# A change to a kernel

A Trainium2 kernel in raw Bass. Each change is traced through the code before it is run; then its result is given, and at the end why.

## The inputs

From the reference program:

~~~python
D_MODEL = 2048
BATCH = 1
SEQ = 512
DEPTH = 2
DEC_BATCH = 8
DEC_SEQ = 8
PAST_LEN = 2048
PAGE_SIZE = 128
N_MIXERS = 2
NORM_EPS = 1e-6
DA_HEAD_DIM = 128
DA_V_DIM = 2 * DA_HEAD_DIM
DA_HEADS = D_MODEL // DA_V_DIM
DA_QK_WIDTH = DA_HEADS * 2 * DA_HEAD_DIM
DA_WIDTH = DA_HEADS * DA_V_DIM
DA_LAYER_INDEX = 1
LAMBDA_INIT = 0.8 - 0.6 * math.exp(-0.3 * (DA_LAYER_INDEX - 1))
Q_BLOCK = 128
RET_HEADS = 8
RET_K_DIM = D_MODEL // RET_HEADS
RET_V_DIM = 2 * RET_K_DIM
RET_QK_WIDTH = RET_HEADS * RET_K_DIM
RET_WIDTH = RET_HEADS * RET_V_DIM
RET_CHUNK = 128
ROPE_BASE = 10000.0
kernel_name = 'hybrid_diffattn_retention_step'
_drawn_inputs = setup_inputs
def setup_inputs(seed: int = 0) -> dict:
    key = jax.random.key(seed)
    ks = jax.random.split(key, 20)
    f = jnp.float32
    n_pages = PAST_LEN // PAGE_SIZE
    n_used = DEC_BATCH * n_pages
    n_phys = n_used + (n_used + 3) // 4
    in_attn = 2 * DA_QK_WIDTH + 2 * DA_WIDTH
    in_ret = 2 * RET_QK_WIDTH + 2 * RET_WIDTH
    def gain(k, n):
        return 1.0 + 0.05 * jax.random.normal(k, (n,), f)
    page_table = jax.random.permutation(ks[5], n_phys)[:n_used].reshape(DEC_BATCH, n_pages).astype(jnp.int32)
    return {
        'x_prompt': jax.random.normal(ks[0], (BATCH, SEQ, D_MODEL), f),
        'x_sample': jax.random.normal(ks[1], (DEC_BATCH, DEC_SEQ, D_MODEL), f),
        'cache_k': jax.random.normal(ks[2], (n_phys, PAGE_SIZE, DA_HEADS, 2 * DA_HEAD_DIM), f),
        'cache_v': jax.random.normal(ks[3], (n_phys, PAGE_SIZE, DA_HEADS, DA_V_DIM), f),
        'page_table': page_table,
        'state_ret': 0.5 * jax.random.normal(ks[4], (DEC_BATCH, RET_HEADS, RET_K_DIM, RET_V_DIM), f),
        'norm_pre_attn': gain(ks[6], D_MODEL),
        'w_in_attn': jax.random.normal(ks[7], (D_MODEL, in_attn), f) * D_MODEL ** -0.5,
        'lambda_q1': 0.1 * jax.random.normal(ks[8], (DA_HEAD_DIM,), f),
        'lambda_k1': 0.1 * jax.random.normal(ks[9], (DA_HEAD_DIM,), f),
        'lambda_q2': 0.1 * jax.random.normal(ks[10], (DA_HEAD_DIM,), f),
        'lambda_k2': 0.1 * jax.random.normal(ks[11], (DA_HEAD_DIM,), f),
        'subln_w_attn': gain(ks[12], DA_V_DIM),
        'w_out_attn': jax.random.normal(ks[13], (DA_WIDTH, D_MODEL), f) * DA_WIDTH ** -0.5,
        'norm_post_attn': gain(ks[14], D_MODEL),
        'norm_pre_ret': gain(ks[15], D_MODEL),
        'w_in_ret': jax.random.normal(ks[16], (D_MODEL, in_ret), f) * D_MODEL ** -0.5,
        'w_out_ret': jax.random.normal(ks[17], (RET_WIDTH, D_MODEL), f) * RET_WIDTH ** -0.5,
        'norm_post_ret': gain(ks[18], D_MODEL),
    }
def setup_inputs(seed=0):
    import zlib
    import numpy as np
    out = dict(_drawn_inputs(seed))
    spreads = {}
    factors = {}
    for name, (base, spread) in spreads.items():
        noise = np.random.default_rng([zlib.crc32(name.encode()), seed]).standard_normal(out[name].shape)
        drawn = base * np.exp(spread * noise) if base else spread * noise
        out[name] = jnp.asarray(drawn.astype(out[name].dtype))
    for name, factor in factors.items():
        out[name] = (out[name] * factor).astype(out[name].dtype)
    return out
~~~

## The kernel

This version passes the check below. Parts that the changes do not touch are left out, as marked.

~~~python
import concourse.bass as bass
from concourse import mybir
from contextlib import ExitStack
import itertools
import math
import numpy as np
D = 2048
SEQ = 512
NB, NQ = 8, 8
SMP = NB * NQ
T = SEQ + SMP
HALF = T // 2
EARLY = 256
PAST, PAGE = 2048, 128
PAGES = PAST // PAGE
HEADS = 8
EPS = 1e-6
# ... lines 18 to 25 left out
KRING, VRING = 4, 8
GROUP = 4
NGROUP = PAGES // GROUP
BATCH = 4
NPICK = 2 * 8 + 2 + 2 * BATCH
HALF_SLOTS = 128
def shape_tables():
# ... lines 33 to 37 left out
    head, half, tok, quarter = r // 64, r // 32 % 2, r % 32 // BATCH, r % BATCH
# ... lines 39 to 77 left out
class Stage:
    def __init__(self, kind, /, **a):
        self.kind, self.a, self.upto = kind, a, {}
def adds(s):
# ... lines 82 to 94 left out
    if k == "evacuate":
        return {f"proj{a['cb']}_drained": 1}
# ... lines 97 to 108 left out
    table = {
# ... lines 110 to 117 left out
        "scores": {"full4": 1, "full5": 1, "drained4": 1, "drained5": 1, "max_ready": 1},
        "p_exp": {"exp_ready": 1}, "p_mix": {"p_ready": 1},
        "p_transpose": {"full4": 1, "drained4": 1},
        "pv": {"full5": 1, "drained5": 1, "o_var": 1, "o_rstd": 1},
        "o_norm": {"o_normed": 1},
        "o_transpose": {"full4": 1, "drained4": 1},
        "store_gated": {"gated_out": 16},
        "store_natural": {"natural_out": 16},
        "place_q": {"full4": 1, "drained4": 1},
        "page": {"k_turned": 1},
        "qk": {"qk_done": 1},
        "row_scores": {"s_drained": 1},
        "soft_new": {"full5": 1, "drained5": 1},
        "soft_max": {"rows_ready": 1},
        "soft_exp": {"e_rows": 1},
        "soft_norm": {"e_normed": 1},
        "e_new": {"full5": 1, "drained5": 1},
# ... lines 135 to 140 stand in the diff
        "rs_keys": {"full4": 1, "full5": 1, "drained4": 1, "drained5": 1, "qd_ready": 1},
        "pad_rows": {"padded_in": 128}, "rs_mask": {"kz_ready": 1},
        "ret_scores": {"full4": 1, "full5": 1, "drained4": 1, "drained5": 1},
        "ret_out": {"full6": 1, "drained6": 1},
        "ret_state": {"full4": 1, "full5": 1, "drained4": 1, "drained5": 1},
# ... lines 146 to 172 left out
    def __init__(self, stages, first=0):
# ... lines 174 to 178 left out
        self.chunks, self.tiles, self.at, self.drains = [], [], 0, {}
# ... lines 180 to 198 left out
    def tile(self):
        n, i, after, a = self.tiles[self.at]
        self.at += 1
        users = [self.drains[a["cb"], b] for b, _, _ in a["pieces"] if (a["cb"], b) in self.drains]
        self.last = Stage("project", drained=max(users, key=lambda u: u[0])[1] if users else None, **a)
        out = [self.last]
        if i == 2 and n + 1 < len(self.chunks):
            out += [Stage("split_w", slot=(n + 1) % 2)] + self.load(n + 3)
        for cb, kinds in after:
            out.append(Stage("evacuate", cb=cb, pieces=a["pieces"], **kinds))
            for b, _, _ in a["pieces"]:
                self.drains[cb, b] = (self.at, out[-1])
        return out
def project_step(out, proj, inserts):
    for i in range(32):
# ... lines 214 to 223 stand in the diff
    def __init__(self):
        self.pages = [(a, q, bl, p) for a in range(HEADS // 2) for q in range(2) for bl in range(BATCH) for p in range(PAGES)]
        self.values = [(a, q, bl, p) for a in range(HEADS // 2) for q in range(2) for bl in range(BATCH) for p in range(PAGES)]
        self.k_loads, self.v_loads = 0, 0
        self.page_of, self.qk_of, self.value_of, self.mix_of = {}, {}, {}, None
    def load_k(self):
# ... lines 230 to 234 left out
        return [Stage("load_k", n=n, pair=a, b=BATCH * q + bl, p=p, freed=self.page_of.get(n - KRING))]
    def load_v(self):
# ... lines 237 to 241 left out
        return [Stage("load_v", n=n, pair=a, b=BATCH * q + bl, p=p, freed=self.value_of.get((n - VRING) // GROUP))]
    def keys(self, h):
        at = {}
        def put(t, *s):
            at.setdefault(t, []).extend(s)
        slot = lambda n: page_slot(n // 2)
        placed = Stage("place_q", pair=h // 2, q=h % 2)
        put(4, placed)
        units = NGROUP * BATCH
        for u in range(units):
            for pp in range(GROUP):
                n = (h * units + u) * GROUP + pp
                page = Stage("page", n=n, u=u, pp=pp, freed=self.qk_of.get(h * units + u - 2))
                self.page_of[n] = page
                if pp == 0 and u:
# ... lines 257 to 263 stand in the diff
        return at
    def scores(self, h, u, placed):
        bl, kg = divmod(u, NGROUP)
        n = (h * NGROUP * BATCH + u) * GROUP
        qk = Stage("qk", u=u, bl=bl, kg=kg, placed=placed, turned=self.page_of[n + GROUP - 1])
        self.qk_of[h * NGROUP * BATCH + u] = qk
        return [qk] + ([Stage("row_scores", bl=bl)] if kg == NGROUP - 1 else [])
    def outputs(self, h):
        at = {}
# ... lines 273 to 286 stand in the diff
            for c in range(GROUP):
                put(t, *self.load_v())
# ... lines 289 to 297 stand in the diff
    for d in ds:
        for i, s in d.items():
            out.setdefault(i, []).extend(s)
    return out
def sample_slots(att, halves):
    at = {}
    for j, h in enumerate(halves):
        mine = {}
        if h is None:
            continue
        if h == 0:
            mine = merge(mine, {-10: [x for _ in range(KRING) for x in att.load_k()],
                                100: [x for _ in range(VRING) for x in att.load_v()]})
        if h % 2 == 0 and h < HEADS:
            mine = merge(mine, {10: [Stage("load_bias_sample", pair=h // 2)]})
        if 0 < h <= HEADS:
            mine = merge(mine, att.outputs(h - 1))
# ... lines 315 to 321 stand in the diff
    at = {}
    for qb in range(4):
# ... lines 324 to 332 stand in the diff
    for s, t, kind, hh in NATURAL_SLOTS:
        for j, slot in enumerate(t):
            at = merge(at, {slot: [Stage("natural", what=kind, hh=hh, j=j)]}, {slot + 2: [Stage("store_natural", what=kind, hh=hh, j=j)]})
    if pair:
# ... lines 337 to 345 stand in the diff
            at = merge(at, {t: [load_gated_attention(part)]}, {t + 10 + k: [split_gated_attention(part, 4 * part + k)] for k in range(4)})
    for x in at.values():
        for y in x:
            y.a.setdefault("g", pair)
    return at
def attention_pairs(att, proj):
    at, segments = {}, []
    for pair in range(HEADS // 2):
        at = merge(at, {2 * HALF_SLOTS * pair + t: x for t, x in attention_pair(att, pair).items()})
        out = []
        for t in range(2 * HALF_SLOTS * pair, 2 * HALF_SLOTS * (pair + 1)):
            out += at.pop(t, []) + proj.tile()
        segments.append(Segment(out, first=pair))
    return segments, {t - HEADS * HALF_SLOTS: x for t, x in at.items()}
def load_gated_attention(part, after=None):
    return Stage("load_x", part=part, kt=4 * part, row=4 * part, width=SEQ if part == 3 else T, layer=0, after=after)
def split_gated_attention(part, kt):
    return Stage("split_x", part=part, kt=kt, width=SEQ if part == 3 else T)
# ... lines 364 to 381 stand in the diff
    out.append(Stage("relay_loads"))
    loads = norm_loads(1)
    for n in range(64):
        out += proj.tile()
# ... lines 386 to 392 left out
def retention_work(h):
    at = {}
    def put(t, *s):
        at.setdefault(t, []).extend(s)
# ... lines 397 to 399 left out
    for which in range(2):
# ... lines 401 to 432 left out
def layer_one(proj):
    at = {}
    last = 192 * HEADS
    for h in range(HEADS):
        at = merge(at, {192 * h + t: x for t, x in retention_work(h).items()})
# ... lines 438 to 440 left out
        at = merge(at, {last - 23 + 8 * n: [load_x(n // 2, n % 2)]})
    for k in range(8):
        at = merge(at, {last - 14 + k // 4 * 8 + k % 4: [split_x(0, k)]})
    tiles = {t: t for t in range(last)}
    first = last
# ... lines 446 to 448 left out
        at = merge(at, {begin + 70 + 6 * k: [split_x(part, k)] for k in range(8)})
        if part > 1:
            at = merge(at, {begin + 2: [load_x(part, 0), load_x(part, 1)]})
    at = merge(at, {first + 3 * 128 + 2: [Stage("relay_loads")]},
               {first + 3 * 128 + 6 + 12 * i: [x] for i, x in enumerate(norm_loads(2))},
               norm_last(first + 3 * 128))
    out = []
    for t in range(first + 4 * 128 + 64):
        out += at.pop(t, [])
        if t in tiles:
            for x in proj.tile():
# ... lines 460 to 496 left out
    at = {3: lambda: n.square(2), 6: lambda: n.scale(2), 10: lambda: n.square(3), 14: lambda: n.transpose(2), 18: lambda: n.scale(3),
          22: lambda: n.square(4), 26: lambda: n.transpose(3), 34: lambda: n.scale(4), 42: lambda: n.transpose(4)}
# ... lines 499 to 508 left out
    at = {3: lambda: n.transpose(2), 4: lambda: n.square(3), 8: lambda: n.scale(3), 12: lambda: n.square(4), 20: lambda: n.transpose(3),
          24: lambda: n.scale(4), 36: lambda: n.transpose(4)}
# ... lines 511 to 514 left out
def norm_last(first):
    at = {first + 16 * s + 19: [Stage("y_sq", s=s, scaled=True)] for s in range(6)}
    squares = [[Stage("y_sq", s=s, lo=lo, hi=hi, scaled=True) for s in (6, 7)] for lo, hi in ((0, EARLY), (EARLY, T))]
    for n, t in enumerate((114, 130, 146)):
        at = merge(at, {first + t: [squares[n // 2][n % 2]]})
    early, late = squares[0][1], squares[1][1]
# ... lines 521 to 530 left out
    at = merge(at, {first + 135: [soon]}, {first + 139: turn(0, True, early, soon) + add(0, soon)},
               {first + 149: turn(1, True, early, sums[0]) + add(1, soon) + store(0)}, {first + 158: store(1)})
# ... lines 533 to 539 left out
def plan_projections():
    proj = Projections()
    xs = list(range(KT))
    rows = list(range(0, KT, CH))
    for pair in range(HEADS // 2):
# ... lines 545 to 571 left out
def plan():
    att = SampleAttention()
    pairs = HEADS // 2
    proj = plan_projections()
# ... lines 576 to 591 left out
def hybrid_step_kernel(nc, x_prompt, x_sample, cache_k, cache_v, page_table, state_ret, norm_pre_attn, w_in_attn,
# ... lines 593 to 596 left out
    ALU, ACT, AX = mybir.AluOpType, mybir.ActivationFunctionType, mybir.AxisListType
    MUL, ADD, SUB, MAX = ALU.mult, ALU.add, ALU.subtract, ALU.max
# ... lines 599 to 621 left out
    with ctx:
# ... lines 623 to 634 left out
        ident, ones = eye[:, 0:128], eye[:, 128:256]
        AREA = 31900
        area = sb("area", [128, AREA])
# ... lines 638 to 660 left out
        e_all, e_new = lay("e_all", [128, PAGES, 128]), lay("e_new", [SMP, 128])
# ... lines 662 to 669 left out
        oS, oQ = lay("oS", [128, 4, SMP]), lay("oQ", [128, 4, SMP])
        rsS = lay("rsS", [128, 128])
# ... lines 672 to 702 left out
        bank = [(low, high)[i // 4][:, i % 4, :] for i in range(8)]
        sem = {n: ctx.enter_context(nc.semaphore(n)) for n in sem_names}
# ... lines 705 to 726 left out
            def done(self, name):
                return self.after(self.stage, name)
            def before(self, name):
                return self.done(name) - self.own.get(name, 0)
# ... lines 731 to 733 left out
            def link(self, ins):
                self.n += 1
                ins.then_inc(self.sem, 1)
                self.eng.wait_ge(self.sem, self.n)
# ... lines 738 to 761 left out
        def _(sp):
# ... lines 763 to 794 left out
                    sp.wait_ge(sem["pv_done"], c.after(freed, "pv_done"))
# ... lines 796 to 808 left out
            def load_bias_prompt(g, head):
                sp.wait_ge(sem["drained5"], c.before("drained5"))
# ... lines 811 to 821 left out
            def load_x_tile(g, t, stage):
                R = TILES[t][1]
# ... lines 824 to 829 left out
            run(sp, c, dict(relay_area=all_done(sp, c), relay_loads=all_done(sp, c), load_w=load_w, load_x=load_gated, load_k=load_k, load_v=load_v, load_bias_sample=load_bias_sample,
                                  load_bias_prompt=load_bias_prompt, load_head=load_head, load_state=load_state,
                                  load_x_tile=load_x_tile, load_norm=load_norm, load_pages=load_pages, load_rope=load_rope, load_tables=load_tables))
        @block.tensor
        def _(pe):
# ... lines 835 to 839 left out
            def mm(out, a, b, start=True, stop=True):
                return nc.tensor.matmul(out, a, b, start=start, stop=stop, skip_group_check=True)
            def tr(out, a, n=128):
                return nc.tensor.matmul(out, a, ident[0:n, 0:n], start=True, stop=True, is_transpose=True, skip_group_check=True)
            def project(g, slot, k, cb, kt, opens, new_chunk, new_x, after_sums, pieces, start, stop, full, drained):
# ... lines 845 to 850 left out
                if opens and drained is not None:
                    pe.wait_ge(sem[f"proj{cb}_drained"], c.after(drained, f"proj{cb}_drained"))
# ... lines 853 to 859 left out
            def scores(g, hp, qb, head):
# ... lines 861 to 867 left out
            def free(n):
                pe.wait_ge(sem[f"drained{n}"], c.before(f"drained{n}"))
            def p_transpose(g, hp, qb, head):
# ... lines 871 to 874 left out
                last.then_inc(sem["full4"], 1)
            def pv(g, hp, qb, head):
                pe.wait_ge(sem["drained4"], c.before("drained4"))
# ... lines 878 to 881 left out
            def o_transpose(g, hp, qb, head):
# ... lines 883 to 886 left out
                last.then_inc(sem["full4"], 1)
# ... lines 888 to 898 left out
            def place_q(g, pair, q):
# ... lines 900 to 902 left out
                mine = qS[:, :, 32 * q:32 * q + 32].rearrange("p j (q s) -> p s j q", s=BATCH)
# ... lines 904 to 906 left out
                last.then_inc(sem["full4"], 1)
            def qk(g, u, bl, kg, placed, turned):
                pe.wait_ge(sem["k_turned"], c.after(turned, "k_turned"))
                pe.wait_ge(sem["drained4"], c.after(placed, "drained4"))
# ... lines 911 to 916 left out
            def soft_new(g, pair, q):
# ... lines 918 to 922 left out
            def e_transpose(g, n):
# ... lines 924 to 929 left out
            def e_new_(g):
                free(5)
                tr(bank[5][0:SMP, 0:128], sN[:]).then_inc(sem["full5"], 1)
            def value(g, m, bl, i, pair, turned):
                mine = lambda a: a.rearrange("k (m b) -> k m b", b=BATCH)[:, :, bl]
                if i == 0:
                    mine_turned = "drained%d" % (4 + bl % 2)
                    pe.wait_ge(sem[mine_turned], c.after(turned[bl], mine_turned))
                    pe.wait_ge(sem["pv_drained"], c.before("pv_drained"))
                pe.wait_ge(sem[f"v_in{m % 2}"], START[f"v_in{m % 2}"] + 16 * GROUP * (m // 2 + 1))
                for cc in range(GROUP):
                    rows = e_all[:, bl * NGROUP + i, :].rearrange("k (m a) -> k m a", a=4)[:, :, cc]
                    last = mm(bank[7][32 * cc:32 * cc + 32, :], rows, Vr[:, m % 2 * GROUP + cc, :],
                              start=i == 0, stop=i == NGROUP - 1 and cc > 0)
                if i == NGROUP - 1:
                    pe.wait_ge(sem["drained5"], c.after(turned[4], "drained5"))
                    last = mm(bank[7][0:32, :], mine(e_new[:]), vS[0:SMP, :], start=False)
                last.then_inc(sem["pv_done"], 1)
            def mix(g, b):
                pe.wait_ge(sem["pv_drained"], c.before("pv_drained"))
                free(5)
                for k in range(4):
                    h = k // 2
                    last = mm(bank[5][:, k * NQ:(k + 1) * NQ], oV[:, k * 128:(k + 1) * 128], picks[:, h * NQ:(h + 1) * NQ])
                last.then_inc(sem["full5"], 1)
# ... lines 955 to 961 stand in the diff
                for e in range(2):
                    last = mm(bank[4][0:SMP, 0:SMP], rkT[:, e, SEQ:T], rqT[:, e, SEQ:T], start=e == 0, stop=e == 1)
                last.then_inc(sem["full4"], 1)
                free(5)
                for e in range(2):
                    last = tr(bank[5][0:SMP, e * 128:(e + 1) * 128], rkT[:, e, SEQ:T])
                last.then_inc(sem["full5"], 1)
            def ret_scores(g, c_):
                lo = c_ * 128
                free(4)
                for e in range(2):
                    last = mm(bank[4][:, 0:128], rkT[:, e, lo:lo + 128], rqT[:, e, lo:lo + 128], start=e == 0, stop=e == 1)
                last.then_inc(sem["full4"], 1)
                free(5)
# ... lines 976 to 978 left out
            def ret_out(g, c_):
                for n in ("drained4", "drained5", "qd_ready", "drained7"):
# ... lines 981 to 987 left out
            def ret_state(g, c_):
                free(4)
                free(5)
                for e in range(2):
                    mm(bank[4 + e][:, :], kd[:, e * 128:(e + 1) * 128], rvn[:, c_, :]).then_inc(sem[f"full{4 + e}"], 1)
# ... lines 993 to 1002 left out
            def rs_state(g, g_, e):
# ... lines 1004 to 1006 left out
                for j in range(4):
                    rows = slice(32 * j, 32 * j + 32)
                    mm(bank[4 + j][:, :], kz[rows, g_, e * 128:(e + 1) * 128], rvz[rows, :]).then_inc(sem[f"full{4 + j}"], 1)
# ... lines 1010 to 1023 left out
            def y_group(g, tiles, after, freed):
# ... lines 1025 to 1029 left out
                for t in tiles:
                    R = TILES[t][1]
# ... lines 1032 to 1047 left out
            def y_tr(g, t, stage, wide, freed):
# ... lines 1049 to 1054 left out
                for part in range(2):
                    if freed is not None:
                        pe.wait_ge(sem["x_sum"], c.after(freed, "x_sum") - 1 + part)
                    for j in range(8 * part, 8 * part + 8):
                        last = mm(to[0:R, j // 4, (j % 4) * 128:(j % 4) * 128 + 128], yT[:, j, t * 128:t * 128 + R], post_diag[:, j, :])
                    last.then_inc(sem["y_full"], 1)
            def x_tr(g, t, in_low, after, freed):
# ... lines 1062 to 1067 left out
                    pe.wait_ge(sem["y_var"], c.before("y_var"))
                for b in range(4):
                    for j in range(4):
                        last = tr(to[:, b, j * 128:j * 128 + R], xn[0:R, t % 2, (4 * b + j) * 128:(4 * b + j + 1) * 128], R)
# ... lines 1072 to 1078 stand in the diff
        @block.scalar
        def _(act):
            c, o = Count(), Order(act, "act")
            def copy(out, in_, scale=1.0):
# ... lines 1083 to 1098 left out
            def split_s(g, kt, k):
                act.wait_ge(sem["gs_ready"], c.before("gs_ready"))
                copy(XH[:, kt, SEQ:T], oQ[:, k, :]).then_inc(sem["w_hi"], 1)
                act.wait_ge(sem["w_hi"], c.done("w_hi"))
            def evacuate(g, cb, kind, hh, pieces, layer=None):
# ... lines 1104 to 1107 left out
                act.wait_ge(sem[f"proj{cb}_drained"], c.before(f"proj{cb}_drained"))
                f, extra = ACT.Copy, None
                if kind == "g":
                    act.wait_ge(sem["drained4"], c.before("drained4"))
# ... lines 1112 to 1117 left out
                elif kind in ("q", "k"):
                    act.wait_ge(sem["carried"], c.before("carried"))
                    act.wait_ge(sem["full4"], c.before("full4"))
                    act.wait_ge(sem["full5"], c.before("full5"))
                    dst = (qT if kind == "q" else kT)[hh][:, cb, :]
                elif kind == "v":
                    act.wait_ge(sem["full4"], c.before("full4"))
# ... lines 1125 to 1132 left out
                else:
                    for n in ("drained4", "drained5", "rotated", "full7", "sp_out") if layer else ("carried", "natural_out"):
# ... lines 1135 to 1143 left out
                last.then_inc(sem[f"proj{cb}_drained"], 1)
                act.wait_ge(sem[f"proj{cb}_drained"], c.done(f"proj{cb}_drained"))
            def p_exp(g, hp, qb, head):
                n = (qb + 1) * 128
                act.wait_ge(sem["max_ready"], c.before("max_ready"))
                for cc in range(2):
                    ins = nc.scalar.activation(sc[:, cc, 0:n], sc[:, cc, 0:n], ACT.Exp, bias=pst[:, cc:cc + 1],
                                               accum_out=pst[:, 2 + cc:3 + cc])
                    if cc:
                        ins.then_inc(sem["exp_ready"], 1)
                    else:
                        o.link(ins)
            def p_transpose(g, hp, qb, head):
                n = (qb + 1) * 128
                act.wait_ge(sem["full4"], c.done("full4"))
                act.wait_ge(sem["full5"], c.before("full5"))
                copy(pT[:, 0:n], bank[4][:, 0:n]).then_inc(sem["drained4"], 1)
            def natural(g, what, hh, j):
# ... lines 1162 to 1171 left out
                if j < 2:
                    ins = copy(dst[:, at:at + 2, cols], bank[n][:, :].rearrange("p (a b) -> p a b", a=2))
                else:
                    ins = copy(dst[0:SMP, at, cols], bank[n][0:SMP, 0:256])
                ins.then_inc(sem[f"drained{n}"], 1)
            def store_natural(g, what, hh, j):
# ... lines 1178 to 1185 left out
                else:
                    act.dma_start(ds[:, col], src[0:SMP, at, :]).then_inc(sem["natural_out"], 16)
            def store_gated(g, hp, qb, head):
                act.wait_ge(sem["drained4"], c.before("drained4"))
# ... lines 1190 to 1197 left out
            def e_transpose(g, n):
                if n % 2 == 0:
                    act.wait_ge(sem["full4"], c.done("full4"))
                    copy(e_all[:, n * GROUP:(n + 1) * GROUP, :].rearrange("p a b -> p (a b)"), bank[4][:, :]).then_inc(sem["drained4"], 1)
            def o_copy(g, after, freed):
                act.wait_ge(sem["pv_done"], c.after(after, "pv_done"))
# ... lines 1204 to 1206 left out
            def store_sample(g, pair):
# ... lines 1208 to 1213 left out
                copy(kn_s[:], bank[5][0:SMP, 0:256]).then_inc(sem["drained5"], 1)
            def pad_rows(g):
                act.wait_ge(sem["drained5"], c.before("drained5"))
# ... lines 1217 to 1225 left out
                copy(kd[:], bank[5][:, 0:256], scale=hc[:, 386:387]).then_inc(sem["drained5"], 1)
# ... lines 1227 to 1240 left out
                act.wait_ge(sem["drained4"], c.before("drained4"))
                act.wait_ge(sem["drained5"], c.before("drained5"))
# ... lines 1243 to 1260 left out
            def x_sq(g, t, stage, after):
                R = TILES[t][1]
# ... lines 1263 to 1269 left out
            def x_scale(g, t, by, after, weighed, freed):
                if by == "act":
                    R = TILES[t][1]
# ... lines 1273 to 1281 left out
            def store_x(g, t, stage, after):
                R = TILES[t][1]
# ... lines 1284 to 1296 left out
        def _(dve):
            c, o = Count(), Order(dve, "dve")
            v = nc.vector
            def variance(ss, n):
                return v.tensor_scalar(ss, ss, 1.0 / n, EPS, MUL, ADD)
# ... lines 1302 to 1346 left out
            def scores(g, hp, qb, head):
# ... lines 1348 to 1353 left out
                for cc in range(2):
                    dve.wait_ge(sem[f"drained{4 + cc}"], c.done(f"drained{4 + cc}"))
                    ins = v.reduce_max(pst[:, cc:cc + 1], sc[:, cc, 0:n], AX.X, negate=True)
                    if cc:
                        ins.then_inc(sem["max_ready"], 1)
                    else:
                        o.link(ins)
            def p_mix(g, hp, qb, head):
# ... lines 1362 to 1366 left out
                v.scalar_tensor_tensor(out=sc[:, 0, 0:n], in0=sc[:, 1, 0:n], scalar=pst[:, 5:6], in1=sc[:, 0, 0:n],
                                       op0=MUL, op1=ADD).then_inc(sem["p_ready"], 1)
            def pv(g, hp, qb, head):
                dve.wait_ge(sem["p_ready"], c.before("p_ready"))
                dve.wait_ge(sem["full5"], c.done("full5"))
                v.tensor_copy(oP[:], bank[5][:, 0:256]).then_inc(sem["drained5"], 1)
                dve.wait_ge(sem["drained5"], c.done("drained5"))
                o.link(v.tensor_tensor_reduce(out=sc[:, 1, 0:256], in0=oP[:], in1=oP[:], scale=1.0, scalar=0.0, op0=MUL, op1=ADD,
                                              accum_out=pst[:, 6:7]))
                variance(pst[:, 6:7], 256).then_inc(sem["o_var"], 1)
            def o_norm(g, hp, qb, head):
                dve.wait_ge(sem["o_rstd"], c.before("o_rstd"))
                v.tensor_scalar(oP[:], oP[:], pst[:, 7:8], None, MUL).then_inc(sem["o_normed"], 1)
            def o_transpose(g, hp, qb, head):
                dve.wait_ge(sem["full4"], c.done("full4"))
# ... lines 1382 to 1384 left out
                for e in range(2):
                    ins = v.scalar_tensor_tensor(out=gP[:, e, :], in0=bank[4][:, e * 128:(e + 1) * 128], scalar=subln[:, e:e + 1],
                                                 in1=sg[:, e, qb * 128:(qb + 1) * 128], op0=MUL, op1=MUL)
                    if e:
                        ins.then_inc(sem["drained4"], 1)
                    else:
                        o.link(ins)
            def place_q(g, pair, q):
                dve.wait_ge(sem["qk_done"], c.before("qk_done"))
                dve.wait_ge(sem["full4"], c.done("full4"))
                for a in range(4):
                    rows = slice(32 * a, 32 * a + 32)
                    ins = v.tensor_copy(qrow[rows, :, a:32:4], bank[4][rows, :].rearrange("p (m q) -> p m q", q=NQ))
                    if a < 3:
                        o.link(ins)
                    else:
                        ins.then_inc(sem["drained4"], 1)
# ... lines 1402 to 1411 left out
            def row_scores(g, bl):
# ... lines 1413 to 1416 left out
                for kg in range(NGROUP):
                    part = slice(kg * 128, kg * 128 + 128)
                    ins = v.scalar_tensor_tensor(out=in_turn(sS[:, bl * 512 + kg * 128:bl * 512 + kg * 128 + 128]), in0=in_turn(dist_past[:, part]),
# ... lines 1420 to 1423 left out
                    else:
                        ins.then_inc(sem["s_drained"], 1)
                dve.wait_ge(sem["s_drained"], c.done("s_drained"))
                o.link(v.reduce_max(gmax[:, bl:bl + 1], sS[:, cols], AX.X))
            def soft_new(g, pair, q):
# ... lines 1429 to 1431 left out
                v.tensor_tensor(sN[:], bank[5][:, 0:SMP], pair_row[:, at:at + SMP], ADD).then_inc(sem["drained5"], 1)
                dve.wait_ge(sem["drained5"], c.done("drained5"))
# ... lines 1434 to 1447 left out
            def soft_norm(g):
# ... lines 1449 to 1457 left out
                for n in range(BATCH):
                    part = sS[:, n * 512:(n + 1) * 512]
                    ins = v.tensor_scalar(part, part, row_all[:, n:n + 1], None, MUL)
                    if n < BATCH - 1:
                        o.link(ins)
                    else:
                        ins.then_inc(sem["e_normed"], 1)
            def e_transpose(g, n):
# ... lines 1466 to 1468 left out
                                  ).then_inc(sem["drained5"], 1)
            def e_new_(g):
                dve.wait_ge(sem["full5"], c.done("full5"))
                v.tensor_copy(e_new[:], bank[5][0:SMP, 0:128]).then_inc(sem["drained5"], 1)
            def mix(g, b):
                dve.wait_ge(sem["full5"], c.done("full5"))
                v.tensor_copy(oS[:, :, b * NQ:(b + 1) * NQ], bank[5][:, 0:32].rearrange("p (k q) -> p k q", k=4)
                              ).then_inc(sem["drained5"], 1)
            def sample_sq(g):
                dve.wait_ge(sem["drained5"], c.before("drained5"))
# ... lines 1479 to 1489 stand in the diff
                    view = lambda a: a[:].rearrange("p (h e) q -> p h e q", h=2)[:, :, e, :]
                    ins = v.scalar_tensor_tensor(out=view(oQ), in0=view(oS), scalar=subln[:, e:e + 1], in1=view(sgS[pair % 2]),
                                                 op0=MUL, op1=MUL)
                    if e:
                        ins.then_inc(sem["gs_ready"], 1)
                    else:
                        o.link(ins)
            def carry(g, what):
                for n in ("proj0_drained", "proj1_drained", "drained4", "drained5", "qk_done", "full4", "full5", "pv_done"):
                    dve.wait_ge(sem[n], c.before(n))
                if what == "vg":
                    for hh in range(2):
                        o.link(v.tensor_copy(vS[0:SMP, hh * 256:hh * 256 + 256], vn[hh][0:SMP, 4, :]))
# ... lines 1503 to 1519 left out
            def rope_(g, which, part):
                dst, mine = (rqT, rkT)[which], raw[which]
                cos, sin = [rope[:, n * T:(n + 1) * T].rearrange("p (o t) -> p o t", o=1) for n in range(2)]
                if part == 0:
                    for n in ("proj0_drained", "proj1_drained", "full4", "full5"):
# ... lines 1525 to 1530 left out
                else:
                    v.tensor_tensor(dst[:], dst[:], rt[:], ADD).then_inc(sem["rotated"], 1)
                    dve.wait_ge(sem["rotated"], c.done("rotated"))
            def rs_keys(g):
# ... lines 1535 to 1539 left out
                for b_ in range(2):
                    mine = lambda a: a.rearrange("p e (j b i) -> p e j b i", b=2, i=NQ)[:, :, :, b_, :]
                    ins = v.tensor_tensor(qz[:, b_, :, :].rearrange("p e (j r) -> p e j r", r=32)[:, :, :, b_ * NQ:(b_ + 1) * NQ],
                                          mine(rqT[:, :, SEQ:T]),
                                          mine(hc[:, 256:320].rearrange("p (e n) -> p e n", e=1)).broadcast_to([128, 2, 4, NQ]), MUL)
                    if b_:
                        ins.then_inc(sem["qd_ready"], 1)
                    else:
                        o.link(ins)
                dve.wait_ge(sem["full4"], c.done("full4"))
                v.tensor_tensor(sTz[:].rearrange("p (j r) -> p j r", r=32)[:, :, 0:16], bank[4][0:SMP, 0:SMP].rearrange("p (j r) -> p j r", r=16),
                                hc[0:SMP, 320:384].rearrange("p (j r) -> p j r", r=16), MUL).then_inc(sem["drained4"], 1)
            def rs_mask(g):
# ... lines 1553 to 1555 left out
                for b_ in range(2):
                    ins = v.tensor_scalar(kz[:, b_, :], knz[:], hc[:, 384 + b_:385 + b_], None, MUL)
                    if b_:
                        ins.then_inc(sem["kz_ready"], 1)
                    else:
                        o.link(ins)
            def ret_scores(g, c_):
                dve.wait_ge(sem["full6"], c.before("full6"))
                dve.wait_ge(sem["full4"], c.done("full4"))
                v.tensor_tensor(sT[:], bank[4][:, 0:128], hc[:, 0:128], MUL).then_inc(sem["drained4"], 1)
            def ret_state(g, c_):
                dve.wait_ge(sem["full6"], c.before("full6"))
                dve.wait_ge(sem["sp_out"], c.before("sp_out"))
                for e in range(2):
                    dve.wait_ge(sem[f"drained{4 + e}"], c.before(f"drained{4 + e}"))
                    dve.wait_ge(sem[f"full{4 + e}"], c.done(f"full{4 + e}"))
                    if c_:
                        ins = v.scalar_tensor_tensor(out=Sp[:, e, :], in0=Sp[:, e, :], scalar=hc[:, 387:388], in1=bank[4 + e][:, :],
                                                     op0=MUL, op1=ADD)
                    else:
                        ins = v.tensor_copy(Sp[:, e, :], bank[4 + e][:, :])
                    ins.then_inc(sem[f"drained{4 + e}"], 1)
            def ret_rstd(g, t, n):
                dve.wait_ge(sem["drained6"], c.before("drained6"))
                variance(rst[:, t:t + n], 512).then_inc(sem["o_var"], 1)
# ... lines 1581 to 1583 left out
            def rs_state(g, g_, e):
                dve.wait_ge(sem["full6"], c.before("full6"))
                for j in range(4):
                    dve.wait_ge(sem[f"full{4 + j}"], c.done(f"full{4 + j}"))
                    mine = Sin[:, 2 * j + g_, e * 512:(e + 1) * 512]
# ... lines 1589 to 1605 left out
            def y_sq(g, s, lo=0, hi=T, scaled=False):
                dve.wait_ge(sem["y_sq"], c.done("y_sq"))
                if s:
                    o.link(v.tensor_tensor(yacc[:, lo:hi], yacc[:, lo:hi], ysq[:, 0, lo:hi], ADD))
                    v.tensor_tensor(yacc[:, lo:hi], yacc[:, lo:hi], ysq[:, 1, lo:hi], ADD).then_inc(sem["y_acc"], 1)
                else:
                    v.tensor_tensor(yacc[:], ysq[:, 0, :], ysq[:, 1, :], ADD).then_inc(sem["y_acc"], 1)
                dve.wait_ge(sem["y_acc"], c.done("y_acc"))
            def y_rstd(g):
# ... lines 1615 to 1617 left out
                v.tensor_scalar(yss[:, 0, 0:4], sums[:, 0:4], 1.0 / D, EPS, MUL, ADD).then_inc(sem["y_var"], 1)
            def y_group(g, tiles, after, freed):
# ... lines 1620 to 1624 left out
                v.tensor_scalar(yss[:, 0, lo:hi], sums[:, lo:hi], 1.0 / D, EPS, MUL, ADD).then_inc(sem["y_var"], 1)
            def y_sum(g, t, wide, turn, rstd, left):
# ... lines 1627 to 1629 left out
                for part in range(2):
                    dve.wait_ge(sem["y_full"], c.after(turn, "y_full") - 1 + part)
                    cols = slice(part * 1024, part * 1024 + 1024)
                    v.scalar_tensor_tensor(out=xt[0:R, t, cols], in0=src[0:R, 2 * part:2 * part + 2, :].rearrange("p a b -> p (a b)"),
                                           scalar=yss[0:R, 1, t:t + 1], in1=xt[0:R, t, cols], op0=MUL, op1=ADD).then_inc(sem["x_sum"], 1)
            def y_tr(g, t, stage, wide, freed):
# ... lines 1636 to 1638 left out
                for part in range(2):
                    dve.wait_ge(sem["y_full"], c.done("y_full") - 1 + part)
                    cols = slice(part * 1024, part * 1024 + 1024)
                    v.scalar_tensor_tensor(out=xt[0:R, t, cols], in0=src[0:R, 2 * part:2 * part + 2, :].rearrange("p a b -> p (a b)"),
                                           scalar=yss[0:R, 1, t:t + 1], in1=xt[0:R, t, cols], op0=MUL, op1=ADD).then_inc(sem["x_sum"], 1)
            def x_sq(g, t, stage, after):
                R = TILES[t][1]
                dve.wait_ge(sem["x_sq"], c.done("x_sq"))
                variance(xss[0:R, t, 0:1], D).then_inc(sem["x_var"], 1)
            def x_scale(g, t, by, after, weighed, freed):
                if by == "dve":
                    R = TILES[t][1]
# ... lines 1651 to 1659 left out
                    dve.wait_ge(sem["x_hi"], c.done("x_hi") - 3 + b)
                    to = (slice(None), slice(4 * b, 4 * b + 4), slice(t * 128, t * 128 + R))
                    last = v.tensor_tensor(XL[to], src[:, b, :].rearrange("p (a t) -> p a t", a=4)[:, :, 0:R], XH[to].bitcast(f32), SUB)
                last.then_inc(sem["x_lo"], 1)
# ... lines 1664 to 1670 stand in the diff
        @block.gpsimd
        def _(pool):
            c = Count()
            begin(pool, POOL_NAMES)
# ... lines 1675 to 1686 left out
            def rsqrt(out, a, name, R=128, n=1):
                nc.gpsimd.tensor_tensor(out, a, power[0:R, 0:n], ALU.pow).then_inc(sem[name], 1)
            def pv(g, hp, qb, head):
                pool.wait_ge(sem["o_var"], c.done("o_var"))
# ... lines 1691 to 1697 stand in the diff
            def y_rstd(g):
                pool.wait_ge(sem["y_var"], c.done("y_var"))
                rsqrt(yss[:, 1, 0:4], yss[:, 0, 0:4], "y_rstd", n=4)
                rsqrt(yss[0:SMP, 1, 4:5], yss[0:SMP, 0, 4:5], "y_rstd", R=SMP)
            def y_group(g, tiles, after, freed):
                pool.wait_ge(sem["y_var"], c.done("y_var"))
                lo, hi = tiles[0], min(tiles[-1], 3) + 1
                rsqrt(yss[:, 1, lo:hi], yss[:, 0, lo:hi], "y_rstd", n=hi - lo)
                if 4 in tiles:
                    rsqrt(yss[0:SMP, 1, 4:5], yss[0:SMP, 0, 4:5], "y_rstd", R=SMP)
            def x_sq(g, t, stage, after):
                R = TILES[t][1]
                pool.wait_ge(sem["x_var"], c.done("x_var"))
                rsqrt(xss[0:R, t, 1:2], xss[0:R, t, 0:1], "x_rstd", R)
            def x_weigh(g, t, after, freed):
                R = TILES[t][1]
# ... lines 1714 to 1743 left out
~~~

## The check

Each version is built for the chip and then run in the instruction-level simulator with its race detector on. The run must end, and the outputs must be finite and agree with the reference within bounds. A version can fail by a data race, a semaphore race, a deadlock, NaN or inf, wrong values, a read of memory that it has not written, or a refusal by the build. The simulator fills memory that was never written with NaN and refuses most reads of bytes that still belong to an earlier tile.

## Change 1, to the kernel above

~~~diff
--- before.py
+++ after.py
@@ -135,6 +135,7 @@
         "value": {"pv_done": 1}, "o_copy": {"pv_drained": 1},
         "mix": {"full5": 1, "drained5": 1},
         "sample_sq": {"sq_ready": 1, "full4": 1, "drained4": 1, "s_rstd": 1},
+        "sample_spread": {"root_placed": 1, "full4": 1, "drained4": 1},
         "sample_gate": {"gs_ready": 1},
         "store_sample": {"gs_out": 16},
         "carry": {"carried": 1},
@@ -214,10 +215,11 @@
         out += inserts.get(i, []) + proj.tile()
     assert not any(i > 31 for i in inserts)
 def prompt_stages(hp, qb, late=0):
-    at = {-2 if qb else 0: "scores", 1: "p_exp", 4: "p_mix", 9: "p_transpose", 13: "pv", 18: "o_norm", 22 + late: "o_transpose", 24 + late: "store_gated"}
+    at = {0: "scores", 1: "p_exp", 4: "p_mix", RHYTHM: "p_transpose", 2 * RHYTHM: "pv", 20: "o_norm", 28 + late: "o_transpose", 30 + late: "store_gated"}
     return {i: [Stage(k, hp=hp, qb=qb)] for i, k in at.items()}
-VALUES_FROM = 22
-PROMPT_FROM = 2, 37
+RHYTHM = 8
+VALUES_FROM = 26
+PROMPT_FROM = 2, 26
 def page_slot(k):
     return 2 + 4 * k
 class SampleAttention:
@@ -257,7 +259,7 @@
                     put(slot(u * GROUP + pp), *self.scores(h, u - 1, placed))
                 put(slot(u * GROUP + pp), page, *self.load_k())
         put(page_slot(2 * units), *self.scores(h, units - 1, placed))
-        put(28, Stage("soft_new", pair=h // 2, q=h % 2))
+        put(42, Stage("soft_new", pair=h // 2, q=h % 2))
         put(HALF_SLOTS + 4, Stage("soft_max", pair=h // 2, q=h % 2))
         put(HALF_SLOTS + 6, Stage("soft_exp"))
         put(HALF_SLOTS + 11, Stage("soft_norm"))
@@ -273,14 +275,15 @@
         def put(t, *s):
             at.setdefault(t, []).extend(s)
         turned = [Stage("e_transpose", n=n) for n in range(NGROUP)]
+        last = h == HEADS - 1
         for n in range(NGROUP):
-            put(17 + 2 * n, turned[n])
+            put(18 + (2 if last else RHYTHM) * (n // 2), turned[n])
         turned.append(Stage("e_new"))
-        put(25, turned[-1])
-        gap = 8 if h < HEADS - 1 else 6
+        put(34, turned[-1])
+        first, gap = (22, 6) if last else (VALUES_FROM, RHYTHM)
         for m in range(BATCH * NGROUP):
             bl, i = divmod(m, NGROUP)
-            t = VALUES_FROM + gap * m
+            t = first + gap * m
             value = Stage("value", m=h * BATCH * NGROUP + m, bl=bl, i=i, pair=h // 2, turned=turned)
             self.value_of[h * BATCH * NGROUP + m] = value
             put(t, value)
@@ -289,9 +292,10 @@
             if i == NGROUP - 1:
                 put(t + 2, Stage("o_copy", after=value, freed=self.mix_of))
                 self.mix_of = Stage("mix", b=BATCH * (h % 2) + bl)
-                put(t + 5, self.mix_of)
+                put(t + gap, self.mix_of)
         if h % 2:
-            put(VALUES_FROM + gap * 15 + 6, Stage("sample_sq"))
+            put(first + gap * 17, Stage("sample_sq"))
+            put(first + gap * 18, Stage("sample_spread"))
         return at
 def merge(*ds):
     out = {}
@@ -315,7 +319,7 @@
         if h < HEADS:
             mine = merge(mine, att.keys(h))
         if h >= 3 and h % 2:
-            mine = merge(mine, {48: [Stage("sample_gate", pair=(h - 3) // 2)], 50: [Stage("store_sample", pair=(h - 3) // 2)]})
+            mine = merge(mine, {46: [Stage("sample_gate", pair=(h - 3) // 2)], 48: [Stage("store_sample", pair=(h - 3) // 2)]})
         at = merge(at, {HALF_SLOTS * j + t: x for t, x in mine.items()})
     return at
 def prompt_head(head, base, late=0):
@@ -324,9 +328,9 @@
         for t, x in prompt_stages(head % 2, qb, 0 if qb else late).items():
             for y in x:
                 y.a["head"] = head
-            at = merge(at, {base + 21 * qb + t: x})
+            at = merge(at, {base + 3 * RHYTHM * qb + t: x})
     return at
-NATURAL_SLOTS = ((1, (93, 100, 107), "k", 0), (3, (130, 137, 144), "k", 1), (4, (163, 163, 172), "v", 0), (6, (226, 226, 235), "v", 1))
+NATURAL_SLOTS = ((1, (93, 100, 107), "k", 0), (3, (132, 140, 148), "k", 1), (4, (164, 172, 180), "v", 0), (6, (228, 236, 244), "v", 1))
 STEP_ORDER = ((0, "q"), (0, "k"), (1, "q"), (1, "k"), (0, "v"), (0, "g"), (1, "v"), (1, "g"))
 def attention_pair(att, pair):
     at = {}
@@ -337,9 +341,9 @@
         at = merge(prompt_head(2 * pair - 1, PROMPT_FROM[0]), at)
     else:
         at = merge(at, {2: [Stage("load_consts")], 90: [Stage("lambda_dot")], 95: [Stage("lambda_exp")], 100: [Stage("row_tables")]})
-    at = merge({HALF_SLOTS: [Stage("carry", what="qk")]}, at, prompt_head(2 * pair, HALF_SLOTS + PROMPT_FROM[1], 7),
+    at = merge({HALF_SLOTS: [Stage("carry", what="qk")]}, at, prompt_head(2 * pair, HALF_SLOTS + PROMPT_FROM[1], 11),
                sample_slots(att, (2 * pair - 1 if pair else None, 2 * pair)),
-               {150: [Stage("load_bias_prompt", head=2 * pair)], 248: [Stage("load_bias_prompt", head=2 * pair + 1)]},
+               {130: [Stage("load_bias_prompt", head=2 * pair)], 240: [Stage("load_bias_prompt", head=2 * pair + 1)]},
                {2 * HALF_SLOTS + 16: [Stage("carry", what="vg")]})
     if pair == HEADS // 2 - 1:
         for part, t in enumerate((232, 240)):
@@ -364,18 +368,18 @@
 def attention_tail(att, proj, begun):
     pairs = HEADS // 2
     at = merge(begun, prompt_head(HEADS - 1, PROMPT_FROM[0]), sample_slots(att, (2 * pairs - 1, 2 * pairs)))
-    at = merge(at, {54: [load_gated_attention(2, proj.last)], 98: [load_gated_attention(3, proj.last)]})
+    at = merge(at, {54: [load_gated_attention(2, proj.last)], 108: [load_gated_attention(3, proj.last)]})
     for k in range(8):
-        at = merge(at, {108 + 3 * k: [split_gated_attention(2 + k // 4, 8 + k)]})
+        at = merge(at, {112 + 3 * k: [split_gated_attention(2 + k // 4, 8 + k)]})
     for n in range(128):
         at = merge(at, {n: proj.tile()})
-    for n in range(40):
-        at = merge(at, {136 + n * 11 // 4: proj.tile()})
+    for n in range(52):
+        at = merge(at, {136 + n * 9 // 4: proj.tile()})
     out = []
-    for t in range(2 * HALF_SLOTS):
+    for t in range(2 * HALF_SLOTS + 4):
         out += at.pop(t, [])
     assert not at
-    for n in range(24):
+    for n in range(12):
         out += proj.tile()
     out.append(Stage("sample_gate", pair=pairs - 1))
     out += [Stage("split_s", kt=12 + k, k=k) for k in range(4)]
@@ -955,7 +959,13 @@
             def sample_sq(g):
                 pe.wait_ge(sem["sq_ready"], c.done("sq_ready"))
                 free(4)
-                mm(bank[4][:, 0:256], ones, oQ[:].rearrange("p a b -> p (a b)")).then_inc(sem["full4"], 1)
+                for k in range(4):
+                    last = mm(bank[4][0:SMP, k // 2 * 2:k // 2 * 2 + 2], oQ[:, k, :], ones[:, 0:2], start=k % 2 == 0, stop=k % 2 == 1)
+                last.then_inc(sem["full4"], 1)
+            def sample_spread(g):
+                pe.wait_ge(sem["root_placed"], c.done("root_placed"))
+                free(4)
+                mm(bank[4][:, 0:2 * SMP], ones[0:SMP, :], oQ[0:SMP, 0:2, :].rearrange("p h q -> p (h q)")).then_inc(sem["full4"], 1)
             def rs_keys(g):
                 pe.wait_ge(sem["rotated"], c.before("rotated"))
                 free(4)
@@ -1072,7 +1082,7 @@
                     last.then_inc(sem["xt_full"], 1)
             run(pe, c, dict(project=project, scores=scores, p_transpose=p_transpose, pv=pv, o_transpose=o_transpose,
                                   natural=natural, place_q=place_q, qk=qk, soft_new=soft_new, e_transpose=e_transpose, e_new=e_new_, mix=mix,
-                                  value=value, sample_sq=sample_sq,
+                                  value=value, sample_sq=sample_sq, sample_spread=sample_spread,
                                   rs_keys=rs_keys, ret_scores=lambda g, c: ret_scores(g, c), ret_out=lambda g, c: ret_out(g, c),
                                   ret_state=lambda g, c: ret_state(g, c),
                                   rs_state=rs_state, rs_out=rs_out, gate=gate, y_rstd=y_rstd, y_group=y_group, y_turn=y_turn, y_tr=y_tr, x_tr=x_tr))
@@ -1479,11 +1489,19 @@
                 dve.wait_ge(sem["gs_out"], c.before("gs_out"))
                 v.tensor_tensor(oQ[:], oS[:], oS[:], MUL).then_inc(sem["sq_ready"], 1)
                 dve.wait_ge(sem["full4"], c.done("full4"))
-                o.link(v.tensor_reduce(rsS[:].rearrange("p (h q) -> p h q", h=2),
-                                       bank[4][:, 0:256].rearrange("p (h e q) -> p h q e", h=2, e=2), AX.X, ADD))
-                variance(rsS[:], 256).then_inc(sem["drained4"], 1)
+                v.tensor_scalar(rsS[0:SMP, 0:4], bank[4][0:SMP, 0:4], 1.0 / 256, EPS, MUL, ADD).then_inc(sem["drained4"], 1)
+            def sample_spread(g):
+                dve.wait_ge(sem["s_rstd"], c.before("s_rstd"))
+                for h in range(2):
+                    ins = v.tensor_scalar(oQ[0:SMP, h, :], ident[0:SMP, 0:SMP], rsS[0:SMP, 4 + 2 * h:5 + 2 * h], None, MUL)
+                    if h:
+                        ins.then_inc(sem["root_placed"], 1)
+                    else:
+                        o.link(ins)
+                dve.wait_ge(sem["full4"], c.done("full4"))
+                v.tensor_copy(rsS[:], bank[4][:, 0:2 * SMP]).then_inc(sem["drained4"], 1)
             def sample_gate(g, pair):
-                dve.wait_ge(sem["s_rstd"], c.before("s_rstd"))
+                dve.wait_ge(sem["drained4"], c.before("drained4"))
                 o4 = oS[:].rearrange("p (h e) q -> p h e q", h=2)
                 o.link(v.tensor_tensor(o4, o4, rsS[:].rearrange("p (h o q) -> p h o q", h=2, o=1).broadcast_to([128, 2, 2, SMP]), MUL))
                 for e in range(2):
@@ -1664,7 +1682,7 @@
             run(dve, c, dict(row_tables=row_tables, load_tables=load_tables, relay_area=all_done(dve, c), relay_loads=all_done(dve, c), lambda_dot=lambda_dot, lambda_exp=lambda_exp,
                              post_scale=post_scale, y_sq=y_sq, y_rstd=y_rstd, y_group=y_group, y_sum=y_sum, y_tr=y_tr, x_sq=x_sq, x_scale=x_scale, x_tr=x_tr, split_w=split_w, split_x=split_x, split_s=split_s, evacuate=evacuate, scores=scores, p_mix=p_mix, pv=pv, o_norm=o_norm, o_transpose=o_transpose,
                                 page=page, place_q=place_q, row_scores=row_scores, soft_new=soft_new, soft_max=soft_max,
-                                soft_norm=soft_norm, e_transpose=e_transpose, e_new=e_new_, mix=mix, sample_sq=sample_sq,
+                                soft_norm=soft_norm, e_transpose=e_transpose, e_new=e_new_, mix=mix, sample_sq=sample_sq, sample_spread=sample_spread,
                                 sample_gate=sample_gate, carry=carry, rope=rope_, load_rope=load_rope,
                                 ret_scores=lambda g, c: ret_scores(g, c), ret_state=lambda g, c: ret_state(g, c),
                                 ret_norm=ret_norm, ret_rstd=ret_rstd, rs_keys=rs_keys, rs_mask=rs_mask, rs_state=rs_state, gate=gate))
@@ -1691,7 +1709,7 @@
                 rsqrt(pst[:, 7:8], pst[:, 6:7], "o_rstd")
             def sample_sq(g):
                 pool.wait_ge(sem["drained4"], c.done("drained4"))
-                rsqrt(rsS[:], rsS[:], "s_rstd", n=128)
+                rsqrt(rsS[0:SMP, 4:8], rsS[0:SMP, 0:4], "s_rstd", R=SMP, n=4)
             def ret_rstd(g, t, n):
                 pool.wait_ge(sem["o_var"], c.done("o_var"))
                 rsqrt(rst[:, 5 + t:5 + t + n], rst[:, t:t + n], "o_rstd", n=n)
~~~

### Trace

1. Hunks in order.
- `adds`: new stage `sample_spread` gives one each of `root_placed`, `full4`, `drained4`.
- `prompt_stages`: offsets become 0, 1, 4, 8, 16, 20, 28, 30; `VALUES_FROM` 22→26; `PROMPT_FROM` (2, 37)→(2, 26).
- `keys`: `soft_new` 28→42.
- `outputs`: e_transposes, `e_new`, `value`, `mix`, `sample_sq` move; `sample_spread` is added.
- `sample_slots`: gate 48→46, store 50→48.
- `prompt_head`: pitch 21→24; natural slots shift.
- `attention_pair`: `late` 7→11, bias loads 150→130 and 248→240. The `carry` "vg" line is context, unchanged.
- `attention_tail`: loads, splits and tile counts move.
- PE: `sample_sq` writes bank 4 `[0:64, 0:4]`; `sample_spread` writes bank 4 `[:, 0:128]`.
- DVE: `sample_sq`, `sample_spread`, `sample_gate` on rsS, oQ, bank 4.
- Pool: rsqrt on `rsS[0:SMP, 4:8]`.

2. The new sums. `mm(bank[4][0:SMP, k // 2 * 2:k // 2 * 2 + 2], oQ[:, k, :], ones[:, 0:2], start=k % 2 == 0, ...)`: lhsT is [128, 64], rhs [128, 2], output [64, 2]. k=0 opens columns 0:2, k=1 adds; k=2 opens 2:4, k=3 adds. Does the second start damage the first group? The Trainium skill's PSUM page says a first matmul clears has_written bits over the bank and quadrants, not the data. Columns 0:2 have finished accumulating by then, so their sums stay.

3. The root and its spread. DVE writes `rsS[0:SMP, 0:4]` and increments drained4; Pool waits `c.done("drained4")` and writes `rsS[0:SMP, 4:8]`; DVE's `sample_spread` waits `s_rstd`. Columns 4 and 6 are the two heads' roots, picked by `4 + 2 * h`. `power[0:64, 0:4]` lies inside the `n=128` use it replaces.
DVE then overwrites oQ with the diagonals. The sample_sq matmuls read oQ, but DVE passed `full4` done in `sample_sq` first. h=0 is linked and h=1 increments `root_placed`, so both diagonals are complete when PE passes its wait. The K=64 matmul of ones `[64, 128]` with oQ `[64, 128]` gives each root on all 128 partitions. `v.tensor_copy(rsS[:], bank[4][:, 0:2 * SMP])` follows `full4` done, which follows the DVE reads of columns 4:8 through root_placed and Pool's reads through s_rstd.

4. Gate. `dve.wait_ge(sem["drained4"], c.before("drained4"))` covers the spread copy only if the spread comes earlier. For odd h below 7: spread at 26 + 8*18 = 170 of its half, which is 42 in the half after; the gate is at 46. For h=7: 22 + 6*18 = 130, within `range(2 * HALF_SLOTS + 4)` since 128 + 130 = 258 < 260; the final gate comes after the loop. That ordering holds. The creation of `sem_names` is left out, so whether `root_placed` gets its semaphore cannot be read; no conclusion is drawn from it.

5. Tail tile counts. 40 + 24 = 64 before, 52 + 12 = 64 after. The last interleaved slot is 136 + 51*9//4 = 250, below 260. The total is conserved.

6. Values against page stages. First value t = 26, e_transposes n=0,1 at 18 and n=2,3 at 26, e_new at 34. Value m=0 (bl=0) needs turned[0] and m=4 (bl=1, slot 58) turned[1]; later batches need turned[2] and turned[3], already issued. The first use of e_new is m=3 at slot 50. At slot 26 the e_transposes are put before the values. These orders stand.

7. Last values against `carry`. For h below 7, m=15 lies at 26 + 8*15 = 146; before the change it was 22 + 120 = 142. `outputs(h - 1)` is laid in half h's 128 slots. For output half 1, in pair 1's `sample_slots(att, (1, 2))`, j=1: m=15 lands at 128 + 146 = 274, formerly 270. The unchanged line `{2 * HALF_SLOTS + 16: [Stage("carry", what="vg")]}` lands at 272. The two have changed places. What does carry touch?

8. `o.link(v.tensor_copy(vS[0:SMP, hh * 256:hh * 256 + 256], vn[hh][0:SMP, 4, :]))` writes vS, both 256-column halves, on DVE. m=15 has bl=3, i=3, so `i == NGROUP - 1` holds and PE runs `mm(bank[7][0:32, :], mine(e_new[:]), vS[0:SMP, :], start=False)`. vS has no pair index, so both touch the same bytes. The pair-1 carry brings pair 1's values, while m=15 of half 1 belongs to pair 0. m=11 at 128 + 114 = 242 is still before the carry; only m=15 crosses.

9. Could carry still wait for that read? It waits `c.before(n)` for a list including `pv_done`, which counts only stages earlier in the list: through m=14 (slot 266), not m=15. So nothing printed makes the DVE write wait for the PE read.

10. Could PE wait for carry instead? For i=3, `value` waits on `v_in` and on `c.after(turned[4], "drained5")`; that e_new drain was at slot 128 + 34, far earlier. The waits on bl's transpose and on pv_drained are under `if i == 0`, at m=12, slot 250. None names `carried`. An indirect path would need a PE stage in slots 272 to 274 that waits on something DVE does after carry. In pair 2's terms these are slots 16 to 18: the prompt's p_transpose is at 2 + 8 = 10, pv at 18, key slots at 2 + 4k, so 14 and 18. `attention_pairs` merges the older `at` first, so value m=15 leads slot 18. Only projection tiles lie between. A tile that opens waits on proj drains; through that wait, an evacuation after the carry inside these two slots would be needed to pass its completion on. The exact tile waits and chunk positions are left out, so this indirect path is not fully excluded, though two slots leave little room for it.

11. Two outcomes follow. With no ordering, the DVE write and PE read of vS are a data race, and the detector is on. Should an unseen wait order them, PE reads pair 1's new values for sample 7 of pair 0, which gives finite wrong numbers. The same crossing recurs for output halves 3 and 5 with later carries; half 7 uses the 22 and 6 branch and has no later carry.

12. Remaining places. `mix` for the odd half's last batch is at 154, `sample_sq` at 162: order mix, squares, spread, gate is 26, 34, 42, 46 in the next pair. oS for the next pair is first written by its own mix, with m=3 at slot 50 and mix at 58, after the gate at 46. `soft_new` at 42 follows e_new at 34, and PE frees bank 5 between them; its remaining lines are left out.

13. Weighing. The spread arithmetic and its handshakes close. The vS crossing is structural: carry at 272, its last reader at 274, neither waiting on the other in printed lines. The race is expected to be met first, with wrong values as the fallback if an unseen wait orders the pair. The forecast is a data race on vS.

Verdict before the run: it fails with a data race (chance of passing: 7 in 100).

### Result

The version failed with a data race.

~~~text
RaceCondition: Single-core race (core 0)
READ(area) without proper synchronization with prior op WRITE(area) which is DVE instruction #673, but this READ is only synchronized with DVE instructions through #657.
Prior Instruction I-46558 : DVE TensorCopy wait:S[pv_done]>=32 out=[dt.float32@area_set+10752:[[31900, 64], [1, 256]]] in=[dt.float32@area_set+4480:[[31900, 64], [1, 256]]]  update:S[dve_order]++1
Current Instruction I-16323 :  PE Matmult wait:S[drained5]>=42 out=[dt.float32@high_banks_set+1536:[[2048, 32], [1, 512]]] in=[dt.float32@area_set+10752:[[31900, 64], [1, 512]], dt.float32@area_set+15427:[[31900, 64], [4, 32]]] start_tensor_calc=False stop_tensor_calc=True tile_size=(64, 32) tile_position=(0, 0)  update:S[pv_done]++1
~~~

## Trying a fix

Steps 7 to 10 found this fault. DVE #673, I-46558, is `carry` writing `vS` at `area_set+10752`; PE I-16323 is the last value's `e_new` matmul reading it, synchronized only through DVE #657. The added `VALUES_FROM = 26` moved that reader past `carry`.

~~~diff
--- before.py
+++ after.py
@@ -345,5 +345,5 @@
                sample_slots(att, (2 * pair - 1 if pair else None, 2 * pair)),
                {130: [Stage("load_bias_prompt", head=2 * pair)], 240: [Stage("load_bias_prompt", head=2 * pair + 1)]},
-               {2 * HALF_SLOTS + 16: [Stage("carry", what="vg")]})
+               {2 * HALF_SLOTS + 20: [Stage("carry", what="vg")]})
     if pair == HEADS // 2 - 1:
         for part, t in enumerate((232, 240)):
~~~

At slot 276 `carry` follows m=15 at 274, so its `c.before("pv_done")` counts the last read of `vS`. The next pair first reads `vS` at its slot 50, after `e_new` at 34, whose drain follows the copies in the DVE stream. The gate at 46 uses the other `sgS` buffer. The remaining risk is an evacuation between slots 16 and 20 relying on `carried`, or a second fault that this race hid. Chance of passing: 80 in 100.

The patched version gave wrong values.

~~~text
output 0 (1, 512, 2048): relative error 2.884e-01 (under 2e-2 is asked for); farthest at (0, 450, 33): 0.608841061592102 for -4.347863674163818
output 1 (8, 8, 2048): relative error 1.951e-05 (under 2e-2 is asked for); farthest at (1, 7, 990): -0.45953214168548584 for -0.4593459367752075
output 2 (1, 512, 8, 256): relative error 5.412e-07 (under 2e-2 is asked for); farthest at (0, 156, 2, 190): -3.527602434158325 for -3.527597665786743
output 3 (1, 512, 8, 256): relative error 5.407e-07 (under 2e-2 is asked for); farthest at (0, 242, 3, 76): -3.742189645767212 for -3.7421836853027344
output 4 (1, 8, 256, 512): relative error 3.783e-01 (under 2e-2 is asked for); farthest at (0, 6, 202, 220): -0.38257843255996704 for -2.644981622695923
output 5 (8, 8, 8, 256): relative error 5.386e-07 (under 2e-2 is asked for); farthest at (0, 0, 6, 218): -2.4733211994171143 for -2.47332501411438
[cut]
~~~

### A second try, on top of the first

The race is gone and a second fault that it hid shows. Only outputs 0 and 4 exceed their bound among the lines before the cut, and output 1 agrees, so the prompt's attention is wrong. The even head's last `o_transpose` reads `sg` at 128 + 26 + 3 * 8 * 3 + 28 = 254; before the change it was 128 + 37 + 63 + 22 = 250. `sg` has no head index, and step `(1, "g")` fills tiles 224 to 255. Its first column block likely ends some tiles before 255, replacing `sg[:, 0, :]` before that read; token 450 fits `qb` 3. The new offset 28 is at fault. The last read must return to 250 while the first, which needs the even head's own gate, stays at 193. Starting the head earlier would put the next `pv` over `oP` before that first read.

~~~diff
--- before.py
+++ after.py
@@ -216,5 +216,5 @@
     assert not any(i > 31 for i in inserts)
 def prompt_stages(hp, qb, late=0):
-    at = {0: "scores", 1: "p_exp", 4: "p_mix", RHYTHM: "p_transpose", 2 * RHYTHM: "pv", 20: "o_norm", 28 + late: "o_transpose", 30 + late: "store_gated"}
+    at = {0: "scores", 1: "p_exp", 4: "p_mix", RHYTHM: "p_transpose", 2 * RHYTHM: "pv", 20: "o_norm", 24 + late: "o_transpose", 26 + late: "store_gated"}
     return {i: [Stage(k, hp=hp, qb=qb)] for i, k in at.items()}
 RHYTHM = 8
@@ -342,5 +342,5 @@
     else:
         at = merge(at, {2: [Stage("load_consts")], 90: [Stage("lambda_dot")], 95: [Stage("lambda_exp")], 100: [Stage("row_tables")]})
-    at = merge({HALF_SLOTS: [Stage("carry", what="qk")]}, at, prompt_head(2 * pair, HALF_SLOTS + PROMPT_FROM[1], 11),
+    at = merge({HALF_SLOTS: [Stage("carry", what="qk")]}, at, prompt_head(2 * pair, HALF_SLOTS + PROMPT_FROM[1], 15),
                sample_slots(att, (2 * pair - 1 if pair else None, 2 * pair)),
                {130: [Stage("load_bias_prompt", head=2 * pair)], 240: [Stage("load_bias_prompt", head=2 * pair + 1)]},
~~~

The even head's gate reads fall at 193, 202, 226 and 250, the last where it stood in the passing kernel. The first stays behind `(0, "g")` and before the next `pv` at 194, and `o_norm` at 20 still precedes 24. An `o_transpose` now shares a slot with the next `scores`; it is merged first and bank 4 waits separate them. The left-out tile order is the main doubt, followed by another displaced reader. Chance of passing: 82 in 100.

The patched version passed the check.

The passing run confirms both moves together; the patched version was not run on a chip. Both faults are cured by order. The `sg` part rests on a guess at left-out tile order, so "must return to 250" is too strong: the read must precede the overwrite. The patch moves more than that read, taking four slots of the change's spacing from most `o_transpose` and `store_gated` stages.

## Why change 1 failed

The message itself gives the first rule: a read needs synchronization with a prior write. Before the change the last value stood at 270, ahead of `carry` at 272, so `c.before("pv_done")` counted it. The half is likely output half 1: 16 + 15 = 31 printed value stages precede that carry, and the 32 in the message would then need one from the left-out starting count.

A chip is harmed too: the Trainium skill's architecture page says engines run in parallel and meet only through semaphores, so PE can take the next pair's values (not run).

The second rule is that a buffer reused by a later head keeps the old contents only if the last reader stands before the next writer in the list. Ordered waits then give the right order; with the reader behind the writer they can only fix the wrong one, and the result is wrong values without a reported race. For `sg`, the exact slot of the overwriting `evacuate` is left out.

The trace in hindsight. The forecast was right. Steps 7 to 9 decided it, and they hold. The result settles step 10's open doubt, which it had marked as resting on left-out tile waits: no left-out wait ordered PE after the carry's write. It confirms step 11's first outcome. The wrong values of the next run are not step 11's second outcome: they fell on the prompt's outputs, while output 1 agreed. The trace compared no prompt stage with the gate's refill of `sg`, although step 1 listed offset 28; step 12 looked only at the sample side. The patched version passed with both places moved.

To carry over. When stages are moved to new slots and waits are counted from list order, compare the last reader's slot with every unmoved stage that overwrites the same buffer, including projection evacuations and those of the next pair, and go on after the first crossing is found.
